# Last batch's closing rows: the final eight rows loaded and summed in fp32 ahead of the remaining bottom-left blocks

A Trainium2 kernel in Tile, reviewed for correctness before it was run.

## The reference

~~~python
import numpy as np
def setup_inputs():
    B, H, W = 4, 4224, 4224
    return {"x": np.random.randn(B, H, W).astype(np.float32)}
def reference(x):
    B, H, W = x.shape
    ps = np.cumsum(np.cumsum(x, axis=1), axis=2)
    N = min(H, W)
    diag = np.diagonal(ps, axis1=1, axis2=2)
    return np.cumsum(diag, axis=1).astype(np.float32)
import numpy as _np_drawn
_drawn = setup_inputs
def setup_inputs():
    _np_drawn.random.seed(240568524)
    return _drawn()
~~~

## The kernel before

This version passed the check below.

~~~python
from contextlib import ExitStack
import concourse.bass as bass
import concourse.tile as tile
from concourse import bass_utils, mybir
from concourse._compat import with_exitstack
FP32 = mybir.dt.float32
BF16 = mybir.dt.bfloat16
I32 = mybir.dt.int32
AX = mybir.AxisListType
ALU = mybir.AluOpType
ACT = mybir.ActivationFunctionType
@with_exitstack
def kernel_body(
    ctx: ExitStack,
    tc: tile.TileContext,
    x: bass.AP,
    out: bass.AP,
):
    nc = tc.nc
    B, H, W = x.shape
    N = H
    P = 128
    F = 3
    F2 = 2 * F
    GW = P * F
    NG = N // GW
    LB = B - 1
    LG = NG - 1
    T0 = LG * GW
    TB = N - P
    NBUF = 3
    NS = NG // 2
    consts = ctx.enter_context(tc.tile_pool(name="consts", bufs=1))
    strips = ctx.enter_context(tc.tile_pool(name="strips", bufs=NBUF))
    mup = ctx.enter_context(tc.tile_pool(name="mup", bufs=1))
    smalls = ctx.enter_context(tc.tile_pool(name="smalls", bufs=2))
    last = ctx.enter_context(tc.tile_pool(name="last", bufs=1))
    psum_d = ctx.enter_context(
        tc.tile_pool(name="psum_d", bufs=2, space=bass.MemoryType.PSUM)
    )
    psum_s = ctx.enter_context(
        tc.tile_pool(name="psum_s", bufs=1, space=bass.MemoryType.PSUM)
    )
    ctx.enter_context(tc.manual_schedule())
    HC = 528
    src_a = x[LB, T0:TB, :].rearrange("(h p) w -> p h w", p=P)
    head = last.tile([P, 2, HC], FP32, name="head")
    nc.sync.dma_start(out=head, in_=src_a[:, :, N - HC : N])
    def strip_tile():
        return strips.tile([P, F2, N], BF16, name="strip")
    def load_rows(o, b, r0):
        f = o.shape[1]
        nc.gpsimd.dma_start(
            out=o, in_=x[b, r0 : r0 + f * P, :].rearrange("(p f) w -> p f w", f=f)
        )
    prefetched = []
    for i in range(NBUF):
        t = strip_tile()
        if i == 0:
            src_0 = x[0, : F2 * P, :].rearrange("(p f) w -> p f w", f=F2)
            for f in range(0, F2, F):
                nc.gpsimd.dma_start(out=t[:, f : f + F], in_=src_0[:, f : f + F])
        else:
            load_rows(t, 0, i * F2 * P)
        prefetched.append(t)
    hs = last.tile([P, 3], FP32, name="hs")
    nc.vector.reduce_sum(out=hs[:, 0:2], in_=head, axis=AX.X)
    sel = consts.tile([P, 2 * NG - 1], BF16, name="sel")
    nc.vector.memset(sel, 0.0)
    nc.vector.memset(sel[:, NG - 1 : NG], 1.0)
    def upper_mask(f):
        um = consts.tile([P, f, f * P], BF16, name=f"um{f}")
        nc.vector.memset(um, 1.0)
        nc.gpsimd.affine_select(
            out=um,
            in_=um,
            compare_op=ALU.is_gt,
            fill=0.0,
            base=0,
            pattern=[[-1, f], [1, f * P]],
            channel_multiplier=-f,
        )
        return um
    sel_f = consts.tile([P, 2 * NG - 1], FP32, name="sel_f")
    nc.vector.tensor_copy(out=sel_f, in_=sel)
    um6 = upper_mask(F2)
    um3 = upper_mask(F)
    um1 = consts.tile([P, GW], BF16, name="um1")
    nc.vector.memset(um1, 1.0)
    nc.gpsimd.affine_select(
        out=um1,
        in_=um1,
        compare_op=ALU.is_gt,
        fill=0.0,
        base=0,
        pattern=[[1, GW]],
        channel_multiplier=-1,
    )
    ident = consts.tile([P, P], FP32, name="ident")
    nc.vector.memset(ident, 1.0)
    nc.gpsimd.affine_select(
        out=ident,
        in_=ident,
        compare_op=ALU.is_equal,
        fill=0.0,
        base=0,
        pattern=[[-1, P]],
        channel_multiplier=1,
    )
    HP = P // 2
    halves = consts.tile([P, HP], FP32, name="halves")
    nc.vector.tensor_add(out=halves, in0=ident[:, :HP], in1=ident[:, HP:])
    ones_row = consts.tile([NG, GW], FP32, name="ones_row")
    nc.vector.memset(ones_row, 1.0)
    def counted(name, rows, width, pieces):
        ti = consts.tile([P, GW], I32, name="counted")[:rows, :width]
        for c0, c1, base, step, cm in pieces:
            nc.gpsimd.iota(
                ti[:, c0:c1],
                pattern=[[step, c1 - c0]],
                base=base,
                channel_multiplier=cm,
            )
        tf = consts.tile([rows, width], FP32, name=name)
        nc.gpsimd.tensor_copy(out=tf, in_=ti)
        return tf
    to_end = counted("to_end", NG, GW, [(0, GW, GW, -1, 0)])
    def between_groups(name, turned):
        t0 = 1 if turned else 0
        earlier = consts.tile([NG, NG], FP32, name="earlier" + name)
        nc.gpsimd.memset(earlier, 1.0)
        pieces = [(t0, NG, -GW * (1 - t0), GW, -GW)]
        if turned:
            pieces.append((0, 1, GW * LG, GW, -GW))
        apart = counted("apart" + name, NG, NG, pieces)
        for t in (earlier, apart):
            nc.gpsimd.affine_select(
                out=t[:, t0:NG],
                in_=t[:, t0:NG],
                compare_op=ALU.is_gt,
                fill=0.0,
                base=t0,
                pattern=[[1, NG - t0]],
                channel_multiplier=-1,
            )
            if turned:
                nc.gpsimd.memset(t[0:1, :], 0.0)
        return earlier, apart
    order_whole = between_groups("_w", False)
    order_last = between_groups("_l", True)
    weights = counted("weights", P, GW, [(0, GW, 1, 1, -1)])
    nc.gpsimd.affine_select(
        out=weights,
        in_=weights,
        compare_op=ALU.is_ge,
        fill=0.0,
        base=0,
        pattern=[[1, GW]],
        channel_multiplier=-1,
    )
    R = P // 4
    steps = consts.tile([P, P], I32, name="steps")
    nc.gpsimd.iota(steps, pattern=[[4, P]], base=7, channel_multiplier=-1)
    nc.vector.tensor_single_scalar(
        out=steps, in_=steps, scalar=2, op=ALU.arith_shift_right
    )
    weights4 = consts.tile([P, P], FP32, name="weights4")
    nc.vector.tensor_scalar_max(out=weights4, in0=steps, scalar1=0.0)
    ident_h = consts.tile([P, P], BF16, name="ident_h")
    nc.vector.tensor_copy(out=ident_h, in_=ident)
    def matmul(o, lhsT, rhs, start=False):
        nc.tensor.matmul(
            o, lhsT=lhsT, rhs=rhs, start=start, stop=False, skip_group_check=True
        )
    def matmul_on(o, lhsT, rhs):
        te = nc.tensor
        te.add_instruction(
            mybir.InstMatmult(
                start_tensor_calc=False,
                stop_tensor_calc=False,
                tile_position=(0, 0),
                tile_size=(P, P if lhsT.shape[-1] > 64 else 32),
                bass_skip_group_check=True,
                ldweights=False,
                name=nc.get_next_instruction_name(),
                engine=te.engine,
                ins=[
                    te.lower_ap(rhs, opt=False),
                    te.lower_ap(lhsT, opt=False, for_matmul_weights=True),
                ],
                outs=[te.lower_ap(o)],
            )
        )
    weights4_h = consts.tile([P, P], BF16, name="weights4_h")
    nc.vector.tensor_copy(out=weights4_h, in_=weights4)
    ones_col = consts.tile([P, 1], FP32, name="ones_col")
    nc.vector.memset(ones_col, 1.0)
    def fold_in(o, src, c0, c1, w, start=False):
        for c in range(c0, c1, w):
            e = min(c + w, c1)
            if c == c0:
                matmul(o[..., : e - c], ident_h, src[..., c:e], start=start)
            else:
                matmul_on(o[..., : e - c], ident_h, src[..., c:e])
    def act_sum(acc, src, own=None):
        w = src.shape[-1]
        dump = own
        if dump is None:
            dump = src
        nc.scalar.activation(
            out=dump[:, :w], in_=src, func=ACT.Copy, accum_out=acc
        )
    def row_sums(acc, src):
        nc.vector.reduce_sum(out=acc, in_=src, axis=AX.X)
    pairs = []
    def pair_sum(acc, src):
        w = src.shape[-1] // 2
        pair = last.tile([P, w], FP32, name=f"pair{len(pairs)}")
        pairs.append(pair)
        nc.vector.scalar_tensor_tensor(
            out=pair[:, :w],
            in0=src[:, :w],
            scalar=1.0,
            in1=src[:, w:],
            op0=ALU.mult,
            op1=ALU.add,
            accum_out=acc,
        )
    def masked(o, i, m, acc):
        nc.vector.scalar_tensor_tensor(
            out=o,
            in0=i,
            scalar=1.0,
            in1=m,
            op0=ALU.mult,
            op1=ALU.mult,
            accum_out=acc,
        )
    rows6, rows3 = [], []
    for i in range(2):
        rows6.append(consts.tile([P, NG + 1, F2], FP32, name=f"rows6_{i}"))
        rows3.append(consts.tile([P, NG, F], FP32, name=f"rows3_{i}"))
        nc.vector.memset(rows6[i], 0.0)
        nc.vector.memset(rows3[i], 0.0)
    asum = last.tile([P, 2, 2], FP32, name="asum")
    dtot = last.tile([P, 1], FP32, name="dtot")
    hu = last.tile([P, 3], FP32, name="hu")
    hmu = last.tile([P, 3, GW], BF16, name="hmu")
    for h in range(2):
        w = GW - h * P
        masked(hmu[:, h, :w], head[:, h, HC - w : HC], um1[:, :w], hu[:, h : h + 1])
    nc.vector.tensor_sub(out=asum[:, :, 0], in0=hs[:, 0:2], in1=hu[:, 0:2])
    whole_sums = last.tile([NG, LB, GW], FP32, name="whole_sums")
    last_sums = last.tile([NG, GW], FP32, name="last_sums")
    for b in range(B):
        whole = b < LB
        t0 = 0 if whole else 1
        r6, r3 = rows6[b % 2], rows3[b % 2]
        d = psum_d.tile([NG, GW], FP32, name="d")
        first = [True]
        if not whole:
            nc.vector.memset(r6, 0.0)
            nc.vector.memset(r3, 0.0)
        def row_of(j):
            return (j + t0) % NG
        def columns(j, lo, hi, rhs, same=False):
            k = row_of(j)
            lhsT = sel[:, NG - 1 - k : 2 * NG - 1 - k]
            if same:
                matmul_on(d[:, lo:hi], lhsT, rhs)
                return
            matmul(d[:, lo:hi], lhsT, rhs, start=first[0])
            first[0] = False
        def add_up(strip, f, r0, acc, um, fs=0, wp=0, ws=0, by_rows=False):
            nw = f * P // GW
            g = r0 // GW
            hi = r0 + f * P
            for j in range(g + nw + by_rows, NG):
                for q in range(f):
                    columns(j, 0, GW, strip[:, q, j * GW : (j + 1) * GW], q > 0)
            mu = mup.tile([P, f, f * P], BF16, name=f"mu{f}")
            block = strip[:, :, r0:hi]
            nc.vector.tensor_mul(out=mu, in0=block, in1=um)
            nc.vector.tensor_sub(out=block, in0=block, in1=mu)
            if by_rows:
                rowed = mup.tile([P, GW], FP32, name="rowed")
                row_sums(
                    rowed,
                    strip[:, :, hi : hi + GW].rearrange("p q c -> p c q"),
                )
            for h in range(nw):
                for q in range(f):
                    columns(g + h, 0, GW, mu[:, q, h * GW : (h + 1) * GW], q > 0)
            if by_rows:
                k = row_of(g + nw)
                matmul(d, sel_f[:, NG - 1 - k : 2 * NG - 1 - k], rowed)
            if fs:
                for q in range(fs):
                    act_sum(acc[:, q : q + 1], strip[:, q, :hi])
                row_sums(acc[:, fs:], strip[:, fs:, :hi])
            else:
                for q in range(f):
                    act_sum(acc[:, q, 0:1], strip[:, q, wp:ws])
                row_sums(acc[:, :, 1], strip[:, :, ws:hi])
        acc6 = smalls.tile([P, NS, F2], FP32, name="acc6")
        ns = NS if whole else NS - 1
        for s in range(ns):
            strip = prefetched.pop(0) if prefetched else None
            if strip is None:
                strip = strip_tile()
                load_rows(strip, b, s * F2 * P)
            add_up(
                strip, F2, s * F2 * P, acc6[:, s], um6, F, by_rows=whole and s > 0
            )
            if not whole and s == 0:
                diag_b = last.tile([P, P], BF16, name="diag_b")
                nc.gpsimd.dma_start(out=diag_b, in_=x[b, TB:N, TB:N])
            if not whole and s == 1:
                row_sums(hs[:, 2:3], diag_b)
                masked(hmu[:, 2, :P], diag_b, um1[:, :P], hu[:, 2:3])
                nc.vector.tensor_sub(out=dtot, in0=hs[:, 2:3], in1=hu[:, 2:3])
                for h in range(3):
                    columns(LG, h * P, GW, hmu[:, h, : GW - h * P], h > 0)
        a6 = acc6[:, :ns]
        for h in range(2):
            ps = slice(h * HP, (h + 1) * HP)
            k = row_of(h)
            nc.vector.tensor_copy(
                out=r6[ps, k : k + 2 * ns : 2, :], in_=a6[ps]
            )
        strip = strip_tile()
        if whole:
            load_rows(strip[:, :F], b, T0)
            add_up(strip[:, :F], F, T0, r3[:, LG], um3, F - 1)
        else:
            for h in range(2):
                load_rows(strip[:, h * F : h * F + F], b, T0 - (2 - h) * GW)
            add_up(strip[:, :F], F, T0 - 2 * GW, r3[:, row_of(LG - 2)], um3, F - 1)
            ready = psum_s.tile([P, 512], FP32, name="fold")
            for i in range(28):
                matmul(ready, ident_h, um6[:, i % F2, :512], start=True)
            fold_g = psum_s.tile([P, F, 160], FP32, name="fold")
            wp, ws = 1920, 1920 + 1248
            fold_in(fold_g, strip[:, F:], 0, wp, 160, start=True)
            parts = last.tile([P, F, 3], FP32, name="parts")
            add_up(strip[:, F:], F, T0 - GW, parts, um3, wp=wp, ws=ws)
            row_sums(parts[:, :, 2], fold_g)
            row_sums(r3[:, row_of(LG - 1), :], parts)
        if not whole:
            strip = strip_tile()
            part_a = strip[:, 0:2]
            part_b = strip[:, 2, :TB].rearrange("p (s c) -> p s c", s=4)
            spare = strip[:, 3, :]
            acuts = [(1536, N - HC), (0, 1536)]
            for c0, c1 in acuts:
                nc.gpsimd.dma_start(out=part_a[:, :, c0:c1], in_=src_a[:, :, c0:c1])
            CB = TB // 4
            bcut = 768
            for sb, c0, c1 in (
                (0, 0, CB),
                (1, 0, CB),
                (2, 0, CB),
                (3, 0, bcut),
                (3, bcut, CB),
            ):
                r0 = TB + sb * R
                nc.gpsimd.dma_start(
                    out=part_b[:, sb, c0:c1],
                    in_=x[b, r0 : r0 + R, :TB].rearrange("r (k c) -> r k c", k=4)[
                        :, :, c0:c1
                    ],
                )
            fold_a = psum_s.tile([P, 2, 256], FP32, name="fold_a")
            c0, c1 = acuts[0]
            fcuts = [c0, c0 + 768, c0 + 2048, c1]
        def fold_part(i):
            if not whole:
                fold_in(fold_a, part_a, fcuts[i], fcuts[i + 1], 256, start=i == 0)
        for q in range(F2):
            matmul(d[:, q : GW : F2], r6[:, :NG, q], halves)
        for q in range(F):
            matmul(d[:, q : GW : F], r3[:, :, q], ident)
        fold_part(0)
        fold_part(1)
        pu = smalls.tile([NG, 2], FP32, name="pu")
        c1 = mup.tile([NG, GW], FP32, name="c1")
        c2 = whole_sums[:, b, :] if whole else last_sums
        row_sums(pu[:, 0:1], d)
        masked(c2, d, to_end, pu[:, 1:2])
        earlier, apart = order_whole if whole else order_last
        carry_ps = psum_s.tile([NG, 2], FP32, name="carry_ps")
        matmul(carry_ps, earlier, pu, start=True)
        matmul(carry_ps[:, 1:2], apart, pu[:, 0:1])
        fold_part(2)
        carry = smalls.tile([NG, 2], FP32, name="carry")
        nc.vector.tensor_copy(out=carry, in_=carry_ps)
        for i, (to, src) in enumerate(((c1, d), (c2, c1))):
            nc.vector.tensor_tensor_scan(
                out=to,
                data0=ones_row,
                data1=src,
                initial=carry[:, i : i + 1],
                op0=ALU.mult,
                op1=ALU.add,
            )
        if whole:
            continue
        M0 = 2 * P
        E0 = GW - R
        fin_a = psum_s.tile([1, M0], FP32, name="fin_a")
        fin_b = psum_s.tile([1, P - R], FP32, name="fin_b")
        fin_e = psum_s.tile([1, R], FP32, name="fin_e")
        yl = last.tile([1, E0], FP32, name="yl")
        ye = last.tile([1, R], FP32, name="ye")
        def weigh_a(rows, w, start=False):
            matmul(fin_a, rows, w[..., :M0], start=start)
        def weigh_b(rows, w, r0=0, start=False):
            m = P - R - r0
            matmul(fin_b[:, r0:], rows, w[..., :m], start=start)
            matmul(fin_e, rows, w[..., m : m + R], start=start)
        c0, c1 = acuts[1]
        fold_in(fold_a, part_a, c0, c1, 256)
        by_ps = psum_s.tile([P, P], FP32, name="fold")
        for c in range(0, CB, P):
            matmul(by_ps, part_b[:, 0, c : c + P], weights4_h, start=c == 0)
        by = last.tile([P, P], FP32, name="by")
        nc.scalar.copy(out=by, in_=by_ps)
        weigh_b(dtot, weights, start=True)
        weigh_b(ones_col[0:1], last_sums[0:1, M0:])
        row_sums(asum[:, :, 1], fold_a)
        arows = last.tile([P, 2], FP32, name="arows")
        nc.vector.tensor_add(out=arows, in0=asum[:, :, 0], in1=asum[:, :, 1])
        weigh_b(ones_col, by)
        weigh_a(arows[:, 0:1], weights, start=True)
        matmul(fin_a[:, P:], arows[:, 1:2], weights[:, :P])
        weigh_b(arows[:, 0:1], weights[:, M0:])
        weigh_b(arows[:, 1:2], weights[:, P:])
        bsum = last.tile([P, 2, 2], FP32, name="bsum")
        esum = last.tile([P, 3], FP32, name="esum")
        act_sum(bsum[:, 0, 0:1], part_b[:, 1, :512], spare[:, :512])
        pair_sum(bsum[:, 0, 1:2], part_b[:, 1, 512:])
        for i in (1, 0):
            weigh_b(bsum[:, 0, i : i + 1], weights4, R)
        act_sum(bsum[:, 1, 0:1], part_b[:, 2, :448], spare[:, 512:960])
        pair_sum(bsum[:, 1, 1:2], part_b[:, 2, 448:])
        nc.vector.tensor_add(out=yl[:, :M0], in0=fin_a, in1=last_sums[0:1, :M0])
        nc.sync.dma_start(
            out=out[:LB, :].rearrange("b (g i) -> g b i", i=GW), in_=whole_sums
        )
        nc.sync.dma_start(
            out=out[b, :T0].rearrange("(g i) -> g i", i=GW), in_=last_sums[1:NG]
        )
        nc.sync.dma_start(
            out=out[b, T0 : T0 + M0].unsqueeze(0), in_=yl[:, :M0]
        )
        for i in (1, 0):
            weigh_b(bsum[:, 1, i : i + 1], weights4, 2 * R)
        act_sum(esum[:, 0:1], part_b[:, 3, :320], spare[:, 960:1280])
        pair_sum(esum[:, 1:2], part_b[:, 3, 320:bcut])
        pair_sum(esum[:, 2:3], part_b[:, 3, bcut:])
        nc.scalar.copy(out=yl[:, M0:E0], in_=fin_b)
        nc.sync.dma_start(
            out=out[b, T0 + M0 : T0 + E0].unsqueeze(0), in_=yl[:, M0:E0]
        )
        for k in (1, 0, 2):
            matmul(fin_e, esum[:, k : k + 1], weights4[:, :R])
        nc.vector.tensor_copy(out=ye, in_=fin_e)
        nc.sync.dma_start(out=out[b, T0 + E0 : N].unsqueeze(0), in_=ye)
_INS = ['x']
_OUTS = [((4, 4224), 'float32')]
def kernel(**inputs):
    import numpy as _np
    import concourse.bacc as _bacc
    import concourse.tile as _tile
    from concourse import mybir as _mybir
    from concourse.bass_utils import run_bass_kernel_spmd as _run
    nc = _bacc.Bacc("TRN2", target_bir_lowering=False, num_devices=1)
    arrays, args = {}, []
    for name in _INS:
        a = _np.ascontiguousarray(inputs[name])
        if a.dtype.kind in "iu":
            a = a.astype(_np.int64)
        arrays[f"in_{name}_dram"] = a
        args.append(nc.dram_tensor(f"in_{name}_dram", a.shape, _mybir.dt.from_np(a.dtype), kind="ExternalInput").ap())
    for i, (shape, dtype) in enumerate(_OUTS):
        dt = _mybir.dt.from_np(_np.dtype(dtype))
        args.append(nc.dram_tensor(f"out_{i}_dram", shape, dt, kind="ExternalOutput").ap())
    with _tile.TileContext(nc) as tc:
        kernel_body(tc, *args)
    r = _run(nc, [arrays], core_ids=[0])
    got = tuple(r.results[0][f"out_{i}_dram"] for i in range(len(_OUTS)))
    return got[0]
~~~

## The change

The change shortens the end of the last batch by taking the final eight rows (columns below `TB`) out of the last cast DMA blocks. Those rows are loaded early as fp32 on the sync queue, into a free corner of the tile that later holds the other tail blocks. The vector engine reduces them to `end_sums`, and one small matmul adds them to `fin_e`. The last block then covers 24 rows on 96 partitions, so its DMAs, sums and closing matmuls shrink.

~~~diff
--- before.py
+++ after.py
@@ -214,9 +214,9 @@
         nc.vector.reduce_sum(out=acc, in_=src, axis=AX.X)
     pairs = []
     def pair_sum(acc, src):
         w = src.shape[-1] // 2
-        pair = last.tile([P, w], FP32, name=f"pair{len(pairs)}")
+        pair = last.tile([P, w], FP32, name=f"pair{len(pairs)}")[: src.shape[0]]
         pairs.append(pair)
         nc.vector.scalar_tensor_tensor(
             out=pair[:, :w],
             in0=src[:, :w],
@@ -241,8 +241,10 @@
         rows6.append(consts.tile([P, NG + 1, F2], FP32, name=f"rows6_{i}"))
         rows3.append(consts.tile([P, NG, F], FP32, name=f"rows3_{i}"))
         nc.vector.memset(rows6[i], 0.0)
         nc.vector.memset(rows3[i], 0.0)
+    E = 8
+    end_sums = last.tile([E, 1], FP32, name="end_sums")
     asum = last.tile([P, 2, 2], FP32, name="asum")
     dtot = last.tile([P, 1], FP32, name="dtot")
     hu = last.tile([P, 3], FP32, name="hu")
     hmu = last.tile([P, 3, GW], BF16, name="hmu")
@@ -334,9 +336,13 @@
             add_up(strip[:, :F], F, T0, r3[:, LG], um3, F - 1)
         else:
             for h in range(2):
                 load_rows(strip[:, h * F : h * F + F], b, T0 - (2 - h) * GW)
+            tail = strip_tile()
+            ends = tail[:E, 4:6, :].rearrange("p q c -> p (q c)").bitcast(FP32)
+            nc.sync.dma_start(out=ends[:, :TB], in_=x[b, N - E : N, :TB])
             add_up(strip[:, :F], F, T0 - 2 * GW, r3[:, row_of(LG - 2)], um3, F - 1)
+            row_sums(end_sums, ends[:, :TB])
             ready = psum_s.tile([P, 512], FP32, name="fold")
             for i in range(28):
                 matmul(ready, ident_h, um6[:, i % F2, :512], start=True)
             fold_g = psum_s.tile([P, F, 160], FP32, name="fold")
@@ -346,30 +352,30 @@
             add_up(strip[:, F:], F, T0 - GW, parts, um3, wp=wp, ws=ws)
             row_sums(parts[:, :, 2], fold_g)
             row_sums(r3[:, row_of(LG - 1), :], parts)
         if not whole:
-            strip = strip_tile()
+            strip = tail
             part_a = strip[:, 0:2]
             part_b = strip[:, 2, :TB].rearrange("p (s c) -> p s c", s=4)
             spare = strip[:, 3, :]
             acuts = [(1536, N - HC), (0, 1536)]
             for c0, c1 in acuts:
                 nc.gpsimd.dma_start(out=part_a[:, :, c0:c1], in_=src_a[:, :, c0:c1])
             CB = TB // 4
             bcut = 768
-            for sb, c0, c1 in (
-                (0, 0, CB),
-                (1, 0, CB),
-                (2, 0, CB),
-                (3, 0, bcut),
-                (3, bcut, CB),
+            for sb, rows, c0, c1 in (
+                (0, R, 0, CB),
+                (1, R, 0, CB),
+                (2, R, 0, CB),
+                (3, R - E, 0, bcut),
+                (3, R - E, bcut, CB),
             ):
                 r0 = TB + sb * R
                 nc.gpsimd.dma_start(
-                    out=part_b[:, sb, c0:c1],
-                    in_=x[b, r0 : r0 + R, :TB].rearrange("r (k c) -> r k c", k=4)[
-                        :, :, c0:c1
-                    ],
+                    out=part_b[: 4 * rows, sb, c0:c1],
+                    in_=x[b, r0 : r0 + rows, :TB].rearrange(
+                        "r (k c) -> r k c", k=4
+                    )[:, :, c0:c1],
                 )
             fold_a = psum_s.tile([P, 2, 256], FP32, name="fold_a")
             c0, c1 = acuts[0]
             fcuts = [c0, c0 + 768, c0 + 2048, c1]
@@ -426,8 +432,9 @@
         by = last.tile([P, P], FP32, name="by")
         nc.scalar.copy(out=by, in_=by_ps)
         weigh_b(dtot, weights, start=True)
         weigh_b(ones_col[0:1], last_sums[0:1, M0:])
+        matmul(fin_e[:, R - E :], end_sums, weights[:E, :E])
         row_sums(asum[:, :, 1], fold_a)
         arows = last.tile([P, 2], FP32, name="arows")
         nc.vector.tensor_add(out=arows, in0=asum[:, :, 0], in1=asum[:, :, 1])
         weigh_b(ones_col, by)
@@ -454,17 +461,18 @@
             out=out[b, T0 : T0 + M0].unsqueeze(0), in_=yl[:, :M0]
         )
         for i in (1, 0):
             weigh_b(bsum[:, 1, i : i + 1], weights4, 2 * R)
-        act_sum(esum[:, 0:1], part_b[:, 3, :320], spare[:, 960:1280])
-        pair_sum(esum[:, 1:2], part_b[:, 3, 320:bcut])
-        pair_sum(esum[:, 2:3], part_b[:, 3, bcut:])
+        PE = 4 * (R - E)
+        act_sum(esum[:PE, 0:1], part_b[:PE, 3, :320], spare[:PE, 960:1280])
+        pair_sum(esum[:PE, 1:2], part_b[:PE, 3, 320:bcut])
+        pair_sum(esum[:PE, 2:3], part_b[:PE, 3, bcut:])
         nc.scalar.copy(out=yl[:, M0:E0], in_=fin_b)
         nc.sync.dma_start(
             out=out[b, T0 + M0 : T0 + E0].unsqueeze(0), in_=yl[:, M0:E0]
         )
         for k in (1, 0, 2):
-            matmul(fin_e, esum[:, k : k + 1], weights4[:, :R])
+            matmul(fin_e, esum[:PE, k : k + 1], weights4[:PE, :R])
         nc.vector.tensor_copy(out=ye, in_=fin_e)
         nc.sync.dma_start(out=out[b, T0 + E0 : N].unsqueeze(0), in_=ye)
 _INS = ['x']
 _OUTS = [((4, 4224), 'float32')]
~~~

## The check

The check is the build for the chip, then a run in the instruction-level simulator with its race detector on. The run must end, and the outputs must be finite and agree with the reference within bounds. The ways it can end:

A. it passes
B. a data race: two accesses to the same memory (SBUF, PSUM or DRAM) that nothing orders, a PSUM bank conflict among them
C. a semaphore race: a wait that different increments can meet, or an increment or clear that is not ordered with a wait and can change what the wait sees
D. deadlock or hang: instructions wait on each other for ever, whether the build finds the cycle, the simulator stops, or the run times out
E. NaN or inf turns up in an output or on the way
F. wrong values: finite, but they differ from the reference by more than the check allows
G. a read of memory that was never written or still holds another tile's data, or an access out of bounds
H. the build refuses the kernel: no space, an operand or instruction that the hardware rules do not allow, or a check of the builder such as low-precision accumulation
I. the chip stops the program with an error

## The review, before the run

**Strip slots.** This is the riskiest part. `strips` has three buffers. In the last batch the tiles take slots in the order s0=a, s1=b, s2=c, s3=a, then the two-group strip=b and `tail`=c. This is the old order; only the first write to `tail` moves earlier. Every access to s2 lies before that write in program order, so the build can find a slot. The sync queue holds only the `head` load before it, so a wait there blocks nothing that s2's release needs.

**First writer on another queue.** Previously gpsimd DMAs alone filled this tile. Now `nc.sync.dma_start(out=ends[:, :TB], ...)` touches it first, and the gpsimd loads of `part_a` and `part_b` follow on disjoint bytes. They need their own wait for s2's readers, because no overlap ties them to the sync DMA. Tile orders accesses to a reused slot per tile, so this should hold. It deserves the least trust, together with the bitcast.

**Bitcast view.** `tail[:E, 4:6, :]` merges to 8448 contiguous bf16, which is 4224 fp32. It starts at byte 4·4224·2 = 33792, a multiple of 4. The row pitch of 25344 bf16 is even, so it converts exactly to 12672 fp32. The DMA writes 4096 fp32 and `row_sums` reads the same 4096, so nothing unwritten is read. Source and destination are both fp32, so the sync queue does not cast. Rows 4:6 are used by nothing else: `part_a` is 0:2, `part_b` is 2 and `spare` is 3.

**Unwritten partitions.** `part_b[96:128, 3]` is no longer loaded. The three reads of block 3 are limited to `:PE` with PE = 4·(32−8) = 96. The matching `esum` reads use `esum[:PE, ...]`, and `pair_sum` slices its scratch to `src.shape[0]`. The earlier `pair_sum` calls still have 128 partitions.

**DMA shapes.** The block-3 source is [24, 4, w] and the destination is [96, w]. This is the old [32, 4, w] to [128, w] form with a smaller count, and element counts match.

**Weights.** Row 4216+i adds max(0, n−r+1) to output n. `fin_e` starts at n = T0+E0 = 4192, so column 24+j has weight 1+j−i for j ≥ i. That is exactly `weights[:E, :E]` placed at `fin_e[:, R - E :]`. The remaining 24 rows use partitions p = 4r+k. There `weights4` gives floor((4c+7−p)/4) = c−r+1, so `weights4[:PE, :R]` is right. No row is counted twice or dropped.

**PSUM accumulation.** `weigh_b(dtot, weights, start=True)` writes all 32 columns of `fin_e` with the start flag. The new matmul follows without it, so it accumulates on its eight columns. The TensorE queue keeps these writes in order, and the final `tensor_copy` to `ye` comes after all of them. Banks stay at 2 + 6 = 8.

**Operands.** The new matmul has K=8 and M=1 from partition 0; K=1 and K=11 fp32 matmuls already run here. K=96 also starts at partition 0. The partition counts of both operands match in each case.

**Space.** The tiles come to about 207.5 KB per partition plus padding, against roughly 213 KB usable. `end_sums` adds 4 bytes before padding.

**Vector and sync waits.** `row_sums(end_sums, ...)` waits on the sync DMA, which waits only on earlier work, so there is no cycle. TensorE reads `end_sums` much later through a tracked dependency.

**Numerics.** Eight rows are now loaded in fp32 instead of bf16, so the error should not grow.

Names: `E`, `PE`, `rows` and `tail` shadow nothing used later. `tail` is defined and used only when `whole` is false.

Chances: A 87%, B 3%, C 1%, D 1%, E 1%, F 2%, G 1%, H 3%, I 1%.

Forecast: A

## The result

The version passed the check. It also gave the right result on a Trainium2 chip.

## Which parts matter

Each of these was run through the same check:

- the change without its part at lines 218 to 218 (from `pair = last.tile([P, w], FP32, name=f"pair{len(pairs)}")`) of the kernel before: was refused by the build ("AssertionError: scalar_tensor_tensor partition size mismatch: AP[0] has 128 partitions, AP[1] has 96 partitions /   line 497, in kernel: kernel_body(tc, *args) /   line 467, in kernel_body: pair_sum(esum[:PE, 1:2], part_b[:PE, 3, 320:bcut])")
- the change without its part at lines 350 to 350 (from `strip = strip_tile()`) of the kernel before: passed the check

## Why

**The tail tile's slot.** `strips` has three buffers. `NG` is 11 and `NS` is 5, so a whole batch makes six strip tiles. The last batch makes four strips in the loop over `s` (`ns` is 4), one strip for the next two groups and `tail`.

If slots rotate, `tail` takes the slot of the strip for `s` = 2. Every access to that strip stands earlier in the code than `nc.sync.dma_start(out=ends[:, :TB], in_=x[b, N - E : N, :TB])`. The only earlier work on the sync queue is the `head` load, so a wait there holds up nothing that the release needs. `row_sums(end_sums, ends[:, :TB])` waits on that DMA and stands behind earlier vector work, so no cycle forms.

**Sharing the tile.** Keeping a separate `strip = strip_tile()` for the later blocks also passed. `strip = tail` is therefore not what makes the result right. It avoids a seventh strip tile in the last batch, which would need the slot of the strip for `s` = 3. Of the versions that got past the build, only the full one has a sync DMA and gpsimd DMAs filling one tile, and it passed with the race detector on.

**Bytes within the tile.** `ends` lies in rows 4:6, while `part_a`, `part_b` and `spare` use rows 0:2, 2 and 3. The view starts at byte 4·4224·2 = 33792, a multiple of 4. It holds 4224 fp32 values, of which 4096 are written and the same 4096 are read.

The bitcast makes both sides of the DMA fp32. The Trainium skill's page "DMA: Bandwidth & Descriptors" says that a casting DMA must be issued from GpSimd. A bf16 view on the sync queue would break that rule (not run).

**Partitions 96 to 127 of block 3.** With `rows` at `R - E` = 24, the DMA fills only 96 partitions. `PE = 4 * (R - E)` limits the `part_b` and `spare` operands, `esum` and the closing matmul operands to the same 96. A read of block 3 at full height would take in bytes that this tile's DMAs never wrote, left from the slot's earlier strip, and closing matmuls at full height would read unwritten rows of `esum` (not run).

The output of `pair_sum` needed its own cut. Without `[: src.shape[0]]` the build refused the kernel: "scalar_tensor_tensor partition size mismatch: AP[0] has 128 partitions, AP[1] has 96 partitions".

**Accumulation in `fin_e`.** `weigh_b(dtot, weights, start=True)` opens all 32 columns. `matmul(fin_e[:, R - E :], end_sums, weights[:E, :E])` follows without a start flag, so it adds to the last eight.

On the chip, placed before the opening matmul, its sums would be overwritten and the last eight outputs would be wrong (not run). `fin_e` has its own bank: two banks for `d` and six for the `psum_s` tags make eight. A start on `fin_a` or `fin_b` therefore cannot clear its bits.

**Weights.** `fin_e` begins at output 4192, so column 24 + j is output 4216 + j. Row 4216 + i must count j − i + 1 times there when j ≥ i, which is `weights[i, j]`. The other 24 rows sit at partition 4r + k, where `weights4` gives c − r + 1, or 0 where that is negative. Each row is counted once.

**Not settled.** The runs do not show which waits order the gpsimd loads behind the slot's earlier readers; they show only that no race was found. How much SBUF space is left is also not shown, only that the build found enough.

## On a chip

The version gave the right result on a Trainium2 chip, which closes the question for that run but says nothing of speed or of other timings. The Trainium skill's page "PSUM — Partial Sum Buffer" says the chip does not guard the accumulation flags: a mistake gives wrong numbers without an error. The sum in `fin_e` therefore rests on the order in the code, where the matmul with the start flag comes first.

## The review in hindsight

The forecast was right. Three steps decided it. The review found the three reads of block 3 limited to 96 partitions, and noted that "`pair_sum` slices its scratch to `src.shape[0]`". It placed the new matmul after the start on `fin_e`. It also derived the weights for both groups of rows.

The run without the slice confirms that this cut was needed, and that the build is where its absence shows.

The soft place is the sentence "Tile orders accesses to a reused slot per tile, so this should hold." It was a rule relied on, not traced to a wait, and the review said so by naming that place, together with the bitcast, as deserving the least trust. The run of the full version agrees with it but does not show the waits. The run with a separate strip tile does not test it, because there the sync and gpsimd DMAs fill different tiles.

## What to carry to other kernels

When a block is cut to fewer partitions, follow the new count into every operand that shares an instruction with it, scratch outputs included, and into later readers of the results; here one uncut scratch tile made the build refuse the kernel. When a contribution is moved earlier into a PSUM sum, check that it still stands after the matmul carrying the start flag for that bank. When a DMA moves from GpSimd to the sync queue, check that source and destination dtypes match, since a cast during DMA belongs to GpSimd.
